# A change to a kernel

A Trainium2 kernel in Tile for eight cores. Each change is traced through the code before it is run; then its result is given, and at the end why.

## The inputs

From the reference program:

~~~python
D_MODEL = 2048
BATCH = 1
SEQ = 512
DEPTH = 1
CTX_LEN = 256
GRID_W = 64
HEAD_DIM = 128
DA_HEADS = 8
DA_HALF = HEAD_DIM // 2
MLA_HEADS = 8
MLA_NOPE = 128
MLA_ROPE = 64
MLA_V = 128
Q_RANK = 384
KV_RANK = 256
ROPE_DIM = 64
ROPE_BASE = 10000.0
D_FF = 5632
CONV_W = 3
N_MOD = 6
EPS = 1e-6
Q_BLOCK = 128
DA_WIDTH = DA_HEADS * HEAD_DIM
MLA_WIDTH = MLA_HEADS * MLA_V
MIX_WIDTH = DA_WIDTH + MLA_WIDTH
MLA_QK = MLA_NOPE + MLA_ROPE
IN_WIDTH = 3 * DA_WIDTH + Q_RANK + KV_RANK + MLA_ROPE
DA_SCALE = 1.0 / math.sqrt(DA_HALF)
MLA_SCALE = 1.0 / math.sqrt(MLA_QK)
kernel_name = "hybrid_diffattn_mla_convffn_dit_layer"
_drawn_inputs = setup_float32
def setup_float32(seed: int = 0) -> dict:
    key = jax.random.key(0)
    ks = jax.random.split(key, 24)
    f32 = jnp.float32
    def nrm(k, shape, fan_in, gain=1.0):
        return (gain * fan_in ** -0.5) * jax.random.normal(k, shape, f32)
    def gain(k, shape):
        return 1.0 + 0.05 * jax.random.normal(k, shape, f32)
    L = DEPTH
    return {
        "x": jax.random.normal(ks[0], (BATCH, SEQ, D_MODEL), f32),
        "c": jax.random.normal(ks[1], (BATCH, D_MODEL), f32),
        "ctx": jax.random.normal(ks[2], (BATCH, CTX_LEN, D_MODEL), f32),
        "c_ctx": jax.random.normal(ks[3], (D_MODEL,), f32),
        "w_ada": nrm(ks[4], (L, D_MODEL, N_MOD * D_MODEL), D_MODEL, 0.5),
        "b_ada": 0.02 * jax.random.normal(ks[5], (L, N_MOD * D_MODEL), f32),
        "norm1_w": gain(ks[6], (L, D_MODEL)),
        "w_in": nrm(ks[7], (L, D_MODEL, IN_WIDTH), D_MODEL),
        "q_norm_w": gain(ks[8], (L, Q_RANK)),
        "kv_norm_w": gain(ks[9], (L, KV_RANK)),
        "w_uq": nrm(ks[10], (L, Q_RANK, MLA_HEADS * MLA_QK), Q_RANK),
        "w_ukv": nrm(ks[11], (L, KV_RANK, MLA_HEADS * (MLA_NOPE + MLA_V)), KV_RANK),
        "lambda_q1": 0.1 * jax.random.normal(ks[12], (L, DA_HALF), f32),
        "lambda_k1": 0.1 * jax.random.normal(ks[13], (L, DA_HALF), f32),
        "lambda_q2": 0.1 * jax.random.normal(ks[14], (L, DA_HALF), f32),
        "lambda_k2": 0.1 * jax.random.normal(ks[15], (L, DA_HALF), f32),
        "subln_w": gain(ks[16], (L, HEAD_DIM)),
        "w_o": nrm(ks[17], (L, MIX_WIDTH, D_MODEL), MIX_WIDTH),
        "norm2_w": gain(ks[18], (L, D_MODEL)),
        "w_up": nrm(ks[19], (L, D_MODEL, 2 * D_FF), D_MODEL),
        "conv_w": nrm(ks[20], (L, CONV_W, D_FF), CONV_W),
        "conv_b": 0.02 * jax.random.normal(ks[21], (L, D_FF), f32),
        "w_down": nrm(ks[22], (L, D_FF, D_MODEL), D_FF),
        "final_w": gain(ks[23], (D_MODEL,)),
    }
def setup_float32(seed=0):
    import zlib
    import numpy as np
    out = dict(_drawn_inputs(seed))
    spreads = {}
    factors = {'norm1_w': 8.0,
     'q_norm_w': 8.0,
     'kv_norm_w': 8.0,
     'w_uq': 3.329,
     'lambda_q1': 7.862,
     'lambda_k1': 3.184,
     'lambda_q2': 64.0,
     'lambda_k2': 7.039,
     'subln_w': 6.104,
     'norm2_w': 3.615,
     'conv_b': 8.0}
    for name, (base, spread) in spreads.items():
        noise = np.random.default_rng([zlib.crc32(name.encode()), seed]).standard_normal(out[name].shape)
        drawn = base * np.exp(spread * noise) if base else spread * noise
        out[name] = __import__('jax').numpy.asarray(drawn.astype(out[name].dtype))
    for name, factor in factors.items():
        out[name] = (out[name] * factor).astype(out[name].dtype)
    return out
def setup_inputs():
    return {k: jnp.asarray(v).astype(jnp.bfloat16) for k, v in setup_float32(0).items()}
~~~

## The kernel

This version passes the check below. Parts that the changes do not touch are left out, as marked.

~~~python
import math
import numpy as np
import concourse.bass as bass
from concourse import mybir
from concourse.masks import make_identity
AF = mybir.ActivationFunctionType
ALU = mybir.AluOpType
AX = mybir.AxisListType
ET = mybir.EngineType
BF = mybir.dt.bfloat16
F32 = mybir.dt.float32
F16 = mybir.dt.float16
# ... lines 13 to 15 left out
KC = 16
EPS = 1e-6
FF = 704
# ... lines 19 to 30 left out
def _rope_tables():
# ... lines 32 to 37 left out
    ang = pos * inv[f][:, None]
    rot = np.zeros((128, 128))
    for m in range(128):
        if (m % 32) < 16:
            rot[m, m + 16] = -1.0
        else:
# ... lines 44 to 72 stand in the diff
        self.ops = []
    def op(self, eng, dur, fn=None, deps=(), acq=(), rel=(), at=0.0, lat=0.2, pri=0.0):
        self.ops.append(fn)
        return dict(eng=eng, dur=dur, fn=fn, deps=[d for d in deps if d is not None], acq=acq, rel=rel, at=at, lat=lat, pri=pri)
    def run(self):
        assert sorted(ORDER) == list(range(len(self.ops)))
# ... lines 79 to 81 left out
def kernel(tc, ins, outs):
# ... lines 83 to 87 left out
    vec_d = nc.dram_tensor("vec_gather", [8, 8, 128], BF)
    with (
        tc.sbuf_pool(name="sb", bufs=1) as sb,
        tc.sbuf_pool(name="wk", bufs=2) as wk,
        tc.psum_pool(name="ps", bufs=1) as ps,
        tc.manual_schedule(engines={ET.PE, ET.DVE, ET.Activation, ET.Pool, ET.SP}),
    ):
        def psA(shape, dt=F32, name="pA"):
            return ps.tile(shape, dt, name=name, tag="A", bufs=4)
        def psS(shape, dt=F32, name="pS"):
            return ps.tile(shape, dt, name=name, tag="S", bufs=2)
        def opened(dsts, sems=1, stream=None, reads=()):
            return tc.collective(
                replica_groups=GROUPS, shared_outs=dsts, shared_ins=reads, sems=sems, stream=stream
            )
        def send(cc, i, dst, src, pat, mode="repeat", **kw):
            red = mode == "reduce"
            inc = cc.remote_dma_broadcast_einops(dst, src, remote_sem=cc.sems[i], **{mode: pat}, **kw)
            cc.wait_inc(cc.sems[i], inc, acquire=[dst], acquire_for_writing=[src] if red else [])
        def exchange(cc, i, dst, src):
            send(cc, i, dst, src, "R (S t) (c f) -> S (t c) R f", "rearrange", sizes={"c": 8})
        loads = []
        def big(dst, src, depth=3):
            i = nc.sync.dma_start(dst, src)
            if len(loads) >= depth:
                tc.add_manual_dep(
                    i.ins,
                    loads[-depth].ins.name,
                    mybir.DependencyInfo(mybir.DependencyClass.Sync, mybir.DependencyReason.DATA),
                    reason="load pacing",
                )
            loads.append(i)
            return i
        def rsqrt(ms, rows):
            r = wk.tile([128, 1], F32, name="nr", bufs=4)
            nc.gpsimd.tensor_tensor(r[0:rows], ms, mhalf[0:rows], op=ALU.pow)
            return r
        def rstd_of(ssq, n, rows, bias=None, scale=1.0):
            ms = wk.tile([128, 1], F32, name="ms", bufs=4)
            bias = epsb[0:rows, 0:1] if bias is None else bias
            nc.scalar.activation(ms[0:rows], ssq, AF.Identity, bias=bias, scale=scale / n)
# ... lines 129 to 137 stand in the diff
        nc.scalar.dma_start(rowsA[16:32, :], ins["c_ctx"].rearrange("(k f) -> k f", f=128))
        nc.scalar.dma_start(xo[64:96, :], ins["ctx"][0, :, :])
        ident = sb.tile([128, 128], BF, name="ident")
        make_identity(nc, ident[:])
        ident16 = sb.tile([128, 128], F16, name="ident16")
        nc.vector.tensor_copy(ident16[:], ident[:])
# ... lines 144 to 151 left out
        nc.sync.dma_start(bada[:], ins["b_ada"].rearrange("o (v n) -> o v n", v=6)[:, :, bass.ds(pid * 256, 256)])
        rowsN = sb.tile([16, 128], BF, name="rowsN")
        nc.scalar.dma_start(rowsN[:], ins["norm1_w"][0, :].rearrange("(k f) -> k f", f=128))
        nc.sync.dma_start(xo[0:64, :], ins["x"][0, bass.ds(pid * 64, 64), :])
        wada1 = []
        for v in range(2):
            t = sb.tile([128, KC, 256], BF, name=f"wada1_{v}", tag="ada", bufs=4)
            for h in range(2):
                big(
                    t[:, h * 8 : h * 8 + 8, :],
                    ins["w_ada"][0, h * 1024 : h * 1024 + 1024, bass.ds(pid * 256 + v * D, 256)].rearrange(
                        "(k p) n -> p k n", p=128
                    ),
                )
            wada1.append(t)
        wqkv = sb.tile([128, KC, 3, 128], BF, name="wqkv", tag="T5")
# ... lines 168 to 182 stand in the diff
            send(cc, i, G[i].rearrange("p r k t -> p r (k t)"), src.rearrange("p k t -> p (k t)"), "R p f -> S p R f")
        thA = sb.tile([32, 128], F32, name="thA")
        nc.scalar.activation(thA[:], rowsA[:], AF.Tanh, scale=0.5)
        siluA = sb.tile([32, 128], F16, name="siluA")
        nc.vector.scalar_tensor_tensor(siluA[:], thA[:], 1.0, rowsA[:], op0=ALU.add, op1=ALU.mult)
        cps = psA([128, 32], F16, name="cps")
        nc.tensor.transpose(cps[:], siluA[:], ident16[0:32, 0:32])
        cT = sb.tile([128, 2, KC], F16, name="cT")
        nc.vector.tensor_scalar(cT[:].rearrange("p q k -> p (q k)"), cps[:], 0.5, None, op0=ALU.mult)
        aps = psA([128, 4, 2], name="aps")
        def ada1_mm(v):
            for j in range(2):
                o = aps[:, v * 2 + j, :]
                for k in range(KC):
# ... lines 197 to 202 left out
        junk = wk.tile([128, D], BF, name="junk", tag="part", bufs=3)
        ssx = sb.tile([128, 2], F32, name="ssx")
        CA = 1152
        nc.scalar.activation(junk[0:96, 0:CA], xo[:, 0:CA], AF.Square, accum_out=ssx[0:96, 0:1])
        nc.vector.scalar_tensor_tensor(
            junk[0:96, CA:D], xo[:, CA:D], 1.0, xo[:, CA:D], op0=ALU.mult, op1=ALU.mult, accum_out=ssx[0:96, 1:2]
        )
        nc.vector.tensor_tensor(ssx[0:96, 0:1], ssx[0:96, 0:1], ssx[0:96, 1:2], op=ALU.add)
        rx = rstd_of(ssx[0:96, 0:1], float(D), 96)
        xn = wk.tile([96, D], F16, name="xn", tag="part", bufs=3)
        xnT = []
# ... lines 214 to 217 left out
        for h in range(2):
            tp = psA([128, 8, 128], F16, name="xtp")
            for k in range(8):
                kk = h * 8 + k
                nc.tensor.transpose(tp[:, k, 0:96], xn[:, kk * 128 : kk * 128 + 128], ident16[0:96, 0:96])
            t = sb.tile([128, 8, 96], F16, name=f"xnT{h}")
            if h == 0:
                nc.vector.tensor_copy(t[:], tp[:, :, 0:96])
            else:
                nc.scalar.copy(t[:], tp[:, :, 0:96])
            xnT.append(t)
# ... lines 229 to 231 left out
        for i, n in enumerate(("lambda_q1", "lambda_k1", "lambda_q2", "lambda_k2")):
            nc.scalar.dma_start(lamv[:, i, :], ins[n][0, :].partition_broadcast(128))
        rowsB = sb.tile([25, 128], BF, name="rowsB")
        nc.vector.memset(rowsB[:], 0.0)
        for r0, r1, w, src in (
            (16, 17, 128, ins["subln_w"][:, :]),
            (17, 22, 128, ins["conv_b"][0, 0:640].rearrange("(k f) -> k f", f=128)),
            (22, 37, 128, ins["conv_w"][0, :, 0:640].rearrange("j (k f) -> j k f", f=128)),
            (37, 38, 64, ins["conv_b"][:, 640:704]),
            (38, 41, 64, ins["conv_w"][0, :, 640:704]),
        ):
            nc.scalar.dma_start(rowsB[r0 - 16:r1 - 16, 0:w], src)
        adaS = sb.tile([128, 8], F32, name="adaS")
        copied = nc.vector.tensor_copy(adaS[:], aps[:].rearrange("p a q -> p (a q)"))
        send_rows(0)
        send(cc, NQ, adaG[:], adaS[:], "R p f -> S p R f")
# ... lines 248 to 269 stand in the diff
        big(wukv[:], ins["w_ukv"][0, :, :].rearrange("(k p) n -> p k n", p=128))
        blk_t = sb.tile([128, 128], F32, name="blk")
        blk = blk_t[:]
        rps = psA([128, 16], BF, name="rps")
        nc.tensor.transpose(rps[:], rowsN[:], ident[0:16, 0:16])
        n1T = sb.tile([128, 16], F32, name="n1T")
        nc.vector.tensor_copy(n1T[:], rps[:])
        adaV = adaG[:].rearrange("p r (v j q) -> p v q r j", v=2, j=2, q=2)
        aM = sb.tile([128, 2, KC], F32, name="aM")
        for q in range(2):
            nc.vector.scalar_tensor_tensor(
                aM[:, q, :].rearrange("p (r j) -> p r j", j=2),
                adaV[:, 1, q],
                1.0,
                n1T[:].rearrange("p (r j) -> p r j", j=2),
                op0=ALU.add,
                op1=ALU.mult,
# ... lines 287 to 293 stand in the diff
            t = sb.tile([128, KC, 256], BF, name=f"wada2_{v}", tag="ada", bufs=4)
            for a, b in ((0, 6), (6, 11), (11, 16)):
                big(
                    t[:, a:b, :],
                    ins["w_ada"][0, a * 128 : b * 128, bass.ds(pid * 256 + (v + 2) * D, 256)].rearrange(
                        "(k p) n -> p k n", p=128
                    ),
                )
            wada2.append(t)
        load_ada(0)
        for i in range(2):
            big(wo[:, i, :], ins["w_o"][0, bass.ds(pid * 128 + i * 1024, 128), :])
# ... lines 306 to 309 left out
        nc.sync.dma_start(
            xr[:],
            ins["x"][0].rearrange("(t r) d -> r t d", t=4)[bass.ds(pid * 16, 16)].rearrange(
# ... lines 313 to 316 left out
        for i, src in enumerate((ins["norm2_w"][0, :], ins["final_w"])):
            v = src.rearrange("(c f) -> c f", f=256)
            nc.sync.dma_start(nb[:, i, :], v.unsqueeze(0).to_broadcast([16, 8, 256]))
        big(blk, blk_d[:, :])
        vb = sb.tile([128, 4, 256], BF, name="vb")
        a2b = sb.tile([128, 256], F32, name="a2b")
        T = {}
        HALF = (slice(0, 64), slice(64, 128))
        plan = Plan()
        PE, DV, AC, PO, SP = "PE", "DVE", "ACT", "POOL", "SP"
        op = plan.op
        def net(deps, rel=(), dma=1.46, pre=0.8, post=0.35):
            a = op(None, pre - 0.2, None, deps)
            return op("NET", dma, None, [a], rel=rel, lat=post)
        def put(key, fn):
# ... lines 332 to 378 stand in the diff
                )
            for i in range(2):
                nc.tensor.transpose(
                    ctp[:, 192 + i * 96 : 288 + i * 96], cN[:, 384 + i * 128 : 512 + i * 128], ident16[0:96, 0:96]
                )
        def c_out():
            ctp = T["ctp"]
            cT2 = T["cT2"] = wk.tile([128, 480], F16, name="cT2", tag="rt", bufs=3)
            nc.vector.memset(cT2[64:128, 384:480], 0.0)
            nc.vector.tensor_copy(cT2[:, 0:384], ctp[:, 0:384])
            nc.vector.tensor_copy(cT2[0:64, 384:480], ctp[0:64, 384:480])
        def c_share():
            send(cc, NQ + 1, GC[:], T["cT2"][:], "R p f -> S p R f")
            first.__exit__(None, None, None)
        hT = sb.tile([128, KC, 768], F16, name="hT", tag="T3")
        kT = sb.tile([128, 768], F16, name="kT")
        V = sb.tile([128, 6, 128], BF, name="V")
        qT = sb.tile([128, 512], F16, name="qT")
        def acc_alloc():
            T["qps"] = psA([128, 512], name="qps")
            T["kps"] = psA([128, 512], name="kps")
            T["vps"] = psS([128, 1024], name="vps")
        def modulate(k):
            for q, (lo, n, o) in enumerate(((0, 64, 0), (64, 32, 512))):
                nc.vector.tensor_scalar(
                    hT[:, k, o : o + 8 * n].rearrange("p (r t) -> p r t", r=8),
                    G[k // KQ][:, :, k % KQ, lo : lo + n],
                    aM[:, q, k : k + 1],
                    sM[:, q, k : k + 1],
                    op0=ALU.mult,
                    op1=ALU.add,
                )
        def qkv_mm(k):
            if k == 0:
                acc_alloc()
            qps, kps, vps = T["qps"], T["kps"], T["vps"]
            st, sp = k == 0, k == KC - 1
            nc.tensor.matmul(qps[:], lhsT=wqkv[:, k, 0, :], rhs=hT[:, k, 0:512], start=st, stop=sp)
            nc.tensor.matmul(kps[:], lhsT=wqkv[:, k, 1, :], rhs=hT[:, k, 0:512], start=st, stop=sp)
# ... lines 418 to 424 stand in the diff
                )
# ... lines 426 to 449 stand in the diff
                nc.tensor.matmul(
                    T["pr" + name][0:rows, :], lhsT=rotT[0:rows, 0:rows], rhs=raw()[0:rows, :], start=True, stop=True
                )
            def mul1():
                rp = wk.tile([128, 2, 512], F16, name="rp", tag="part", bufs=3)
                t1, T["r2" + name] = rp[:, 0], rp[:, 1]
                T["r1" + name] = t1
                if src is None:
                    nc.gpsimd.tensor_tensor(t1[0:rows, :], raw()[0:rows, :], cosT[0:rows, :], op=ALU.mult)
                else:
                    nc.vector.tensor_tensor(t1[0:rows, :], src()[0:rows, :], cosT[0:rows, :], op=ALU.mult)
            def mul2():
                t2 = T["r2" + name]
                nc.vector.tensor_tensor(t2[0:rows, :], T["pr" + name][0:rows, :], sinT[0:rows, :], op=ALU.mult)
            def add():
                nc.vector.tensor_tensor(
                    dst()[0:rows, :], T["r1" + name][0:rows, :], T["r2" + name][0:rows, :], op=ALU.add
                )
            b = op(PO, 1.1, mul1, deps, acq=("part",)) if src is None else op(DV, 0.6, mul1, [first], acq=("part",))
            a = op(PE, 0.27, rot, [*deps, b if src else None], acq=("A",), rel=("A",) if src else (), pri=pri)
            c = op(DV, 0.6, mul2, [a, b], rel=("A",))
            return op(DV, 0.35, add, [b, c], rel=("part", "rt"))
        def rt16(key):
            T[key] = wk.tile([128, 512], F16, name=key, tag="rt", bufs=3)
            return T[key]
        qr_ = op(AC, 0.48, lambda: nc.scalar.activation(rt16("qraw")[:], T["qps"][:], AF.Copy, scale=DA_SCALE), [qkv],
                 acq=("rt",), rel=("A",))
        kr_ = op(AC, 0.48, lambda: nc.scalar.copy(rt16("kraw")[:], T["kps"][:]), [qkv], acq=("rt",))
# ... lines 478 to 564 left out
        for i0, i1 in ((0, 4), (4, 6)):
            a = op(PE, 0.13 * (i1 - i0), lambda i0=i0, i1=i1: vm_mm(i0, i1), ck, acq=("A",))
            vmd.append(
                op(
                    AC,
                    0.13 * (i1 - i0),
                    lambda i0=i0, i1=i1: nc.scalar.copy(
# ... lines 572 to 578 left out
        def soft(key, mms, deps):
            def mm():
                s = T["s", key] = psS([128, 768], name="sc")
                for lo, hi in ((0, 512), (512, 768)):
                    for i, (qa, ka) in enumerate(mms):
                        nc.tensor.matmul(s[:, lo:hi], lhsT=qa, rhs=ka[:, lo:hi], start=i == 0, stop=i == len(mms) - 1)
            def mx():
                nm = T["nm", key] = wk.tile([128, 1], F32, name="nm", bufs=4)
                nc.vector.tensor_reduce(nm[:], T["s", key][:], op=ALU.max, axis=AX.X, negate=True)
            def ex():
                P = T["P", key] = wk.tile([128, 768], BF, name="P", tag="P", bufs=4)
                sm = T["sm", key] = wk.tile([128, 1], F32, name="sm", bufs=8)
                nc.scalar.activation(P[:], T["s", key][:], AF.Exp, bias=T["nm", key][:], scale=1.0, accum_out=sm[:])
            a = op(PE, 0.6 * len(mms), mm, deps, acq=("S", "P")) if mms else deps[0]
            b = op(DV, 0.87, mx, [a])
            return op(AC, 0.88, ex, [b], rel=("S",))
        def flip_ops(key, src, deps):
# ... lines 596 to 602 stand in the diff
            a = op(PE, 0.64, fl, deps, acq=("A",), rel=("Wn",))
            return op(DV, 0.47, fo, [a], acq=("WT",), rel=("A",))
        def da_tile(t):
            q0 = t * 128
            def pair():
                ss = [psS([128, 768], name="sc") for _ in range(2)]
                T["s", ("a", t)], T["s", ("b", t)] = ss
                for lo, hi in ((0, 512), (512, 768)):
                    for s, p in zip(ss, HALF):
                        nc.tensor.matmul(s[:, lo:hi], lhsT=qT[p, q0 : q0 + 128], rhs=kT[p, lo:hi], start=True, stop=True)
            ab = op(PE, 0.45, pair, [qd, kd, kc_], acq=("S", "S", "P", "P"))
            A, B = soft(("a", t), None, [ab]), soft(("b", t), None, [ab])
            def comb():
                s1, s2 = T["sm", ("a", t)], T["sm", ("b", t)]
                cf = wk.tile([128, 1], F32, name="cf")
                nc.vector.reciprocal(cf[:], s2[:])
                nc.vector.scalar_tensor_tensor(cf[:], cf[:], neglam[:], s1[:], op0=ALU.mult, op1=ALU.mult)
                Wc = T["Wc", t] = wk.tile([128, 768], BF, name="Wc", tag="Wn")
                nc.vector.scalar_tensor_tensor(
                    Wc[:], T["P", ("b", t)][:], cf[:], T["P", ("a", t)][:], op0=ALU.mult, op1=ALU.add
                )
# ... lines 624 to 630 stand in the diff
                    nc.tensor.matmul(po[:], lhsT=T["WT", ("d", t)][:, i, :], rhs=V[:, i, :], start=i == 0, stop=i == 5)
            def sq():
                jk = wk.tile([128, 128], BF, name="jk", bufs=1)
                so = wk.tile([128, 1], F32, name="so")
                nc.scalar.activation(jk[:], T["po", t][:], AF.Square, accum_out=so[:])
                ms = T["oms", t] = wk.tile([128, 1], F32, name="ms", bufs=4)
                nc.scalar.activation(ms[:], so[:], AF.Identity, bias=T["e1", t][:], scale=1.0 / 128.0)
            def ob():
                o = T["ob", t] = wk.tile([128, 128], BF, name="ob")
                nc.vector.tensor_scalar(o[:], T["po", t][:], T["ro", t][:], None, op0=ALU.mult)
            def fl():
                T["ot", t] = psA([128, 128], BF, name="ot")
                nc.tensor.transpose(T["ot", t][:], T["ob", t][:], ident[:])
            def out():
                mT = T["md", t] = wk.tile([128, 128], BF, name="mTd", bufs=4)
                nc.scalar.activation(mT[:], T["ot", t][:], AF.Copy, scale=subs[:])
            a = op(PE, 0.64, val, [f, v_], acq=("A",), rel=("WT",))
            a = op(AC, 0.5, sq, [a])
            a = op(PO, 0.5, lambda: T.__setitem__(("ro", t), rsqrt(T["oms", t][:], 128)), [a])
            a = op(DV, 0.27, ob, [a], rel=("A",))
            a = op(PE, 0.08, fl, [a], acq=("A",))
            return op(AC, 0.3, out, [a], rel=("A",))
        def mla_tile(t):
            q0 = t * 128
            A = soft(("m", t), [(qn[:, q0 : q0 + 128], kn), (qr[:, q0 : q0 + 128], kr)], mla_ready)
            def prob():
                r = wk.tile([128, 1], F32, name="rm")
                nc.vector.reciprocal(r[:], T["sm", ("m", t)][:])
# ... lines 659 to 665 stand in the diff
                    nc.tensor.matmul(po[:], lhsT=Vm[:, i, :], rhs=T["WT", ("m", t)][:, i, :], start=i == 0, stop=i == 5)
            def out():
                mT = T["mm", t] = wk.tile([128, 128], BF, name="mTm", bufs=4)
                nc.scalar.copy(mT[:], T["pom", t][:])
            a = op(PE, 0.64, val, [f, *vmd], acq=("A",), rel=("WT",))
            return op(AC, 0.2, out, [a], rel=("A",))
        def project(t, deps):
            ev, last = [], None
            for n in range(4):
                sl = slice(n * 512, n * 512 + 512)
                def mm(n=n, sl=sl):
                    p = T["wo", t, n] = psA([128, 512], name="wops")
                    nc.tensor.matmul(p[:], lhsT=T["md", t][:], rhs=wo[:, 0, sl], start=True, stop=False)
                    nc.tensor.matmul(p[:], lhsT=T["mm", t][:], rhs=wo[:, 1, sl], start=False, stop=True)
                def out(n=n, sl=sl):
                    if n == 0:
                        T["wop", t] = wk.tile([128, D], BF, name="part", tag="part", bufs=3)
                    nc.scalar.copy(T["wop", t][:, sl], T["wo", t, n][:])
                last = op(PE, 0.6, mm, [*deps, last], acq=("A", "part") if n == 0 else ("A",))
                ev.append(op(AC, 0.48, out, [last] + ev[-1:], rel=("A",)))
            a = op(PO, 0.15, lambda: exchange(T["cc2"], t, T["rv"][t], T["wop", t][:]), [*ev, open2])
            return net([a], ("part",))
        def total(key, src, deps, pri=0.0):
            def mm():
                T["sum", key] = psA([128, 256], name="total")
                for r in range(8):
                    nc.tensor.matmul(T["sum", key][:], lhsT=ident[:], rhs=src()[:, r, :], start=r == 0, stop=r == 7)
            def add():
# ... lines 694 to 711 left out
        def ada_ops(vs, dram, at, sp, after=(), pri=0.0):
            n = 2 * len(vs)
            a = None
            for i in range(len(vs)):
                a = op(PE, 0.5, lambda i=i: ada_mm(vs, i), [a], acq=("A",) if i == 0 else (), at=at[i], pri=pri)
            def col():
                T["as", vs] = sb.tile([128, n], BF, name=f"a2s{n}")
                nc.vector.tensor_copy(T["as", vs][:], T["ap", vs][:])
            def fl():
                T["at", vs] = psA([n, 128], BF, name="ada2tp")
                nc.tensor.transpose(T["at", vs][:], T["as", vs][:], ident[:])
            def row():
                T["ar", vs] = sb.tile([n, 128], BF, name=f"a2r{n}")
                nc.vector.tensor_copy(T["ar", vs][:], T["at", vs][:])
            def share():
                with opened([dram[:, :, :]], stream="c") as cc:
                    send(cc, 0, dram[:, :, :], T["ar", vs][:], "R p f -> S R p f")
            def load():
                src = dram[:, :, :].rearrange("r v f -> r (v f)").unsqueeze(0).to_broadcast([16, 8, n * 128])
                nc.sync.dma_start(vb[:, vs[0] : vs[-1] + 1, :].rearrange("p v f -> p (v f)"), src)
            a = op(DV, 0.1, col, [a], rel=("A",), pri=pri)
            b = op(PE, 0.1, fl, [a], acq=("A",), pri=pri)
            b = op(DV, 0.15, row, [b], rel=("A",), pri=pri)
            c = op(PO, 0.8, share, [b, *after])
            b = op(None, 2.0, None, [c])
            sp = op(SP, 0.4, load, [b, sp])
            return a, op(None, 2.3, None, [sp]), sp, c
        X2 = sb.tile([128, 4, 256], F32, name="X2")
        def stats(src, name, deps, pri=0.0):
# ... lines 741 to 746 left out
                nc.tensor.matmul(T["st", name][:], lhsT=blk, rhs=T["ss", name][:], start=True, stop=True)
# ... lines 748 to 756 left out
        def norm2(t, rs, cond):
            x2 = X2[:, t, :]
            def add():
# ... lines 760 to 778 left out
            def share():
                dst = T["GH", t // 2][:, t % 2]
# ... lines 781 to 793 left out
        def up_mm(t, m, deps, a):
            n = 128 if m < 5 else 64
            segs = [(0, wg_, m * 128), (1, wu_, m * 128)] if m < 5 else [(0, wu_, 640)]
            c0 = t * 128
            for i, W, off in segs:
                def mm(i=i, W=W, off=off):
                    if i == 0:
                        T["pgu", t, m] = psA([128, 512], name="pgu")
                    src = T["GH", t // 2][:, t % 2]
# ... lines 803 to 820 left out
        def act(h, m, deps):
            n = 128 if m < 5 else 64
            lo, hi = (0, 255) if h == 0 else (255, 512)
# ... lines 824 to 850 left out
        def down(t, deps, at):
            ts = slice(t * 128, t * 128 + 128)
            ev = []
            for pair in range(2):
# ... lines 855 to 876 left out
                def out(i, pair=pair):
# ... lines 878 to 880 left out
                    dst = T["dnp", t][:, n * 512 : n * 512 + 512]
# ... lines 882 to 890 left out
        def finish(t, y, cond, end):
            hi = 40.0 - 8.0 * t
            def add():
# ... lines 894 to 901 left out
            def share():
                send(T["cc3"], 4 + t, T["og"][:, t], T["fin", t][:], "R p f -> S p R f")
                if t == 2:
                    T["b3"].__exit__(None, None, None)
                    T["b4"] = opened([T["og"][h, 3] for h in HALF], sems=2, stream="b4")
# ... lines 907 to 911 left out
            def store(h=slice(0, 128)):
                dst = out_d[0, t * 128 : t * 128 + 128, :].rearrange("(r t) (c f) -> (t c) r f", r=8, f=256)
# ... lines 914 to 932 left out
        def load_up(c0, c1, ks, i):
            W, off = ((T["wg"], 0), (T["wu"], 5632))[i]
# ... lines 935 to 941 left out
        def up_weights():
            T["wg"] = sb.tile([128, KC, FF], BF, name="wg", tag="T4")
            T["wu"] = sb.tile([128, KC, 768], BF, name="wu", tag="T3")
            load_up(0, 256, (0, 6, 11, 16), 0)
            load_up(0, 256, (0, 6, 11, 16), 1)
        def buffers():
            for h in range(2):
                T["GH", h] = sb.tile([128, 2, 8, 256], BF, name=f"GH{h}", tag="ada", bufs=4)
            T["aT"] = sb.tile([128, 6, 512], BF, name="aT", tag="ada", bufs=4)
# ... lines 951 to 954 left out
        def factors():
            nc.vector.tensor_scalar(vb[:, 3, :], vb[:, 3, :], 0.5, None, op0=ALU.mult)
            nc.vector.scalar_tensor_tensor(a2b[:], vb[:, 2, :], 1.0, nb[:, 0, :], op0=ALU.add, op1=ALU.mult)
        def down_weights():
            T["wd"] = sb.tile([128, 6, D], BF, name="wd", tag="T2")
            for m in range(5):
                big(T["wd"][:, m, :], ins["w_down"][0, m * 128 : m * 128 + 128, :])
            for i in range(2):
                big(T["wd"][i * 64 : i * 64 + 64, 5, :], ins["w_down"][0, 640:704, :])
        wg_, wu_ = (lambda: T["wg"]), (lambda: T["wu"])
        out_d = out
        summed, shared, sent, out_sent = [], [], [], [None]
        def begin2():
            a = sb.tile([128, 2, 8, 256], BF, name="rv0", tag="T2")
            b = sb.tile([128, 2, 8, 256], BF, name="rv1", tag="ada", bufs=4)
            T["rv"] = [a[:, 0], a[:, 1], b[:, 0], b[:, 1]]
            dsts = T["rv"] + [T["GH", t // 2][:, t % 2] for t in range(4)]
            T["b2"] = opened(dsts, sems=8, stream="b2")
            T["cc2"] = T["b2"].__enter__()
        def begin3():
            T["yr"] = sb.tile([128, 4, 8, 256], BF, name="yr", tag="T3")
            T["og"] = sb.tile([128, 4, 8, 256], BF, name="og", tag="T4")
            dsts = [T["yr"][:, t] for t in range(4)] + [T["og"][:, t] for t in range(3)]
# ... lines 978 to 988 stand in the diff
            A = da_tile(t)
            rs = project(t, [M, A])
            GHd.append(norm2(t, rs, cond))
        sp = op(SP, 0.01, down_weights, [sp, *summed[:2]])
        mul, ev = {}, {}
        a = extra = None
        for t in range(4):
# ... lines 996 to 1004 stand in the diff
        open3 = op(PO, 0.8, begin3, [a, *sent])
        pd = None
        ys = []
        for t in range(4):
            deps = [mul[0, m] for m in range(6)] + ([mul[1, m] for m in range(6)] if t else [])
            pd, y = down(t, deps + [pd], 0.0)
            ys.append(y)
        for t in (0, 1, 2, 3):
            finish(t, ys[t], fac, pd)
        plan.run()
~~~

## The check

Each version is built for the chip and then run in the instruction-level simulator with its race detector on. The run must end, and the outputs must be finite and agree with the reference within bounds. A version can fail by a data race, a semaphore race, a deadlock, NaN or inf, wrong values, a read of memory that it has not written, or a refusal by the build. The simulator fills memory that was never written with NaN and refuses most reads of bytes that still belong to an earlier tile. Tile gives a tile its slot at its first write; tiles of one tag take their slots in the order in which the code first writes them, while other ready work may be reordered; a deadlock over slots is found when the kernel is built.

## Change 1, to the kernel above

~~~diff
--- before.py
+++ after.py
@@ -44,29 +44,29 @@
             rot[m, m - 16] = 1.0
     return np.concatenate([np.cos(ang), np.sin(ang), rot.T], axis=1)
 ORDER = [
-    0, 2, 1, 4, 6, 3, 10, 5, 8, 12, 7, 14, 16, 9, 18, 11, 20, 22, 13, 24, 15, 26, 28, 17,
-    30, 32, 19, 34, 36, 21, 38, 40, 42, 23, 44, 46, 25, 48, 83, 50, 27, 52, 54, 29, 56, 58, 31, 60,
-    62, 33, 71, 79, 112, 35, 72, 37, 75, 73, 39, 74, 41, 43, 45, 47, 76, 49, 77, 51, 78, 53, 55, 80,
-    57, 81, 59, 61, 82, 63, 136, 64, 84, 139, 137, 65, 140, 66, 138, 85, 67, 86, 181, 68, 87, 113, 184, 69,
-    70, 182, 185, 141, 183, 186, 142, 226, 99, 90, 88, 106, 143, 229, 91, 92, 227, 89, 104, 230, 95, 93, 96, 105,
-    94, 100, 107, 228, 97, 114, 102, 98, 101, 144, 231, 110, 103, 145, 128, 111, 146, 173, 129, 115, 147, 130, 187, 174,
-    148, 108, 149, 131, 218, 109, 188, 175, 132, 219, 189, 116, 190, 133, 232, 220, 117, 125, 176, 191, 118, 134, 119, 271,
-    192, 135, 120, 233, 150, 221, 126, 152, 121, 151, 274, 154, 153, 156, 272, 155, 193, 222, 157, 177, 122, 194, 223, 158,
-    234, 275, 124, 159, 123, 224, 178, 235, 179, 160, 225, 263, 180, 236, 273, 237, 195, 264, 313, 333, 309, 340, 378, 374,
-    397, 404, 161, 196, 127, 265, 276, 197, 199, 198, 238, 200, 201, 162, 239, 277, 202, 266, 240, 163, 203, 278, 242, 241,
-    204, 164, 243, 279, 165, 205, 244, 166, 280, 246, 245, 281, 167, 267, 247, 206, 282, 268, 248, 249, 168, 269, 169, 308,
-    250, 283, 270, 207, 284, 170, 171, 285, 208, 287, 172, 251, 286, 209, 288, 289, 291, 290, 310, 292, 210, 252, 293, 317,
-    354, 321, 368, 330, 361, 325, 382, 347, 411, 386, 394, 390, 418, 432, 425, 211, 311, 294, 253, 212, 295, 254, 329, 312,
-    314, 255, 256, 213, 315, 296, 318, 316, 319, 257, 297, 258, 322, 320, 259, 298, 214, 260, 299, 261, 323, 215, 300, 216,
-    301, 262, 326, 324, 217, 327, 302, 303, 331, 328, 304, 305, 334, 306, 332, 307, 335, 341, 336, 337, 342, 338, 348, 343,
-    339, 344, 349, 355, 345, 350, 346, 356, 351, 362, 357, 352, 358, 363, 353, 359, 369, 364, 360, 365, 375, 370, 371, 376,
-    366, 367, 379, 372, 377, 373, 380, 383, 381, 384, 387, 385, 388, 391, 389, 392, 395, 393, 398, 396, 399, 405, 400, 401,
-    406, 402, 412, 407, 403, 413, 408, 419, 414, 409, 415, 420, 410, 416, 439, 421, 417, 422, 440, 423, 441, 424, 426, 442,
-    443, 427, 433, 428, 429, 444, 434, 438, 435, 430, 445, 431, 436, 437, 446, 447, 448, 452, 449, 450, 453, 451, 454, 457,
-    455, 491, 458, 492, 459, 465, 460, 456, 493, 461, 494, 466, 495, 462, 496, 463, 467, 497, 464, 470, 468, 498, 499, 469,
-    471, 500, 504, 472, 478, 473, 501, 505, 502, 479, 474, 506, 503, 475, 476, 480, 483, 481, 477, 482, 484, 485, 517, 486,
-    487, 488, 507, 518, 489, 508, 490, 519, 509, 520, 521, 510, 522, 530, 511, 523, 512, 524, 531, 513, 525, 532, 533, 526,
-    534, 514, 535, 515, 536, 527, 516, 537, 538, 539, 541, 528, 540, 542, 543, 529, 544, 545, 546,
+    0, 3, 1, 2, 6, 9, 4, 7, 12, 10, 5, 15, 18, 13, 16, 21, 19, 8, 24, 27, 22, 30, 25, 28,
+    33, 11, 31, 36, 34, 14, 39, 42, 37, 40, 45, 43, 17, 46, 20, 48, 49, 23, 50, 51, 26, 73, 52, 29,
+    32, 53, 35, 54, 38, 55, 41, 44, 56, 47, 57, 58, 103, 61, 69, 102, 59, 74, 62, 75, 66, 65, 60, 63,
+    70, 76, 64, 77, 71, 72, 67, 68, 78, 89, 80, 96, 81, 126, 79, 92, 127, 85, 104, 93, 82, 129, 128, 97,
+    94, 83, 130, 90, 84, 100, 95, 171, 131, 91, 98, 101, 105, 99, 86, 172, 132, 133, 173, 87, 134, 88, 135, 106,
+    174, 118, 136, 107, 115, 175, 108, 137, 109, 119, 138, 110, 139, 163, 176, 116, 120, 111, 121, 177, 164, 122, 112, 114,
+    178, 208, 113, 165, 123, 166, 124, 209, 167, 125, 117, 140, 210, 303, 323, 330, 299, 368, 394, 364, 387, 168, 179, 142,
+    141, 211, 144, 180, 146, 143, 181, 216, 145, 169, 182, 147, 212, 219, 183, 170, 148, 184, 149, 213, 185, 220, 217, 187,
+    150, 186, 214, 218, 189, 191, 215, 188, 221, 151, 190, 192, 253, 152, 193, 194, 222, 254, 153, 195, 154, 223, 255, 155,
+    224, 156, 261, 256, 225, 196, 157, 226, 227, 257, 298, 197, 228, 158, 315, 320, 401, 307, 337, 344, 311, 351, 358, 380,
+    376, 372, 384, 408, 415, 422, 229, 159, 198, 230, 262, 160, 199, 231, 161, 232, 200, 263, 264, 234, 201, 162, 236, 258,
+    233, 319, 202, 265, 259, 300, 260, 235, 266, 237, 203, 301, 238, 204, 239, 267, 205, 302, 240, 304, 206, 268, 269, 207,
+    305, 270, 241, 271, 308, 306, 309, 242, 272, 312, 243, 310, 244, 313, 245, 246, 273, 316, 274, 247, 314, 317, 321, 318,
+    275, 322, 324, 276, 277, 325, 278, 248, 331, 326, 249, 327, 250, 279, 251, 332, 280, 252, 328, 281, 333, 329, 338, 282,
+    334, 283, 339, 284, 335, 285, 345, 336, 340, 341, 346, 286, 342, 352, 347, 353, 287, 359, 354, 343, 288, 355, 365, 360,
+    361, 289, 356, 366, 290, 362, 357, 291, 369, 367, 363, 292, 370, 348, 293, 373, 371, 294, 349, 374, 295, 350, 296, 377,
+    297, 375, 378, 381, 379, 382, 385, 383, 388, 386, 389, 395, 390, 391, 396, 392, 402, 397, 393, 403, 398, 409, 404, 399,
+    405, 410, 400, 406, 416, 411, 407, 429, 412, 413, 417, 414, 430, 418, 419, 423, 420, 431, 424, 428, 421, 434, 432, 425,
+    435, 433, 426, 427, 436, 437, 438, 442, 439, 440, 443, 441, 444, 447, 445, 481, 448, 449, 482, 455, 450, 451, 483, 446,
+    484, 456, 485, 452, 486, 453, 457, 487, 454, 460, 458, 488, 489, 459, 461, 490, 494, 462, 468, 463, 491, 495, 492, 469,
+    464, 493, 496, 465, 466, 497, 470, 498, 473, 471, 467, 499, 472, 474, 500, 501, 502, 475, 507, 503, 476, 477, 478, 508,
+    479, 504, 480, 509, 505, 510, 511, 506, 512, 520, 513, 514, 515, 521, 516, 522, 523, 524, 525, 517, 526, 518, 527, 528,
+    519, 529, 531, 530, 532, 533, 534, 535, 536,
 ]
 class Plan:
     def __init__(self):
@@ -129,9 +129,7 @@
             return rsqrt(ms[0:rows], rows)
         xo_t = wk.tile([128, D], BF, name="xo", tag="part", bufs=3)
         xo = xo_t[0:96]
-        wc = sb.tile([128, KC, FF], BF, name="wc", tag="T2")
-        def load_c(k0, k1):
-            big(wc[:, k0:k1, :], ins["w_in"][0, k0 * 128 : k1 * 128, 3072:3776].rearrange("(k p) n -> p k n", p=128))
+        wc = sb.tile([128, KC, 88], BF, name="wc", tag="T2")
         rowsA = sb.tile([32, 128], BF, name="rowsA")
         pid = nc.sync.partition_id()
         nc.scalar.dma_start(rowsA[0:16, :], ins["c"][0, :].rearrange("(k f) -> k f", f=128))
@@ -168,15 +166,17 @@
         def load_qkv(k):
             src = ins["w_in"][0, k * 128 : (k + 1) * 128, 0:3072].rearrange("p (s n) -> p s n", s=3)
             return big(wqkv[:, k, :, :], src[:, :, bass.ds(pid * 128, 128)], depth=5)
-        for k in range(4):
-            load_qkv(k)
+        for a in (0, 8):
+            src = ins["w_in"][0, a * 128 : (a + 8) * 128, bass.ds(pid * 88 + 3072, 88)]
+            big(wc[:, a : a + 8, :], src.rearrange("(k p) n -> p k n", p=128))
         NQ = 4
         KQ = KC // NQ
         G_t = sb.tile([128, NQ, 8, KQ, 96], F16, name="G", tag="T4")
         G = [G_t[:, i] for i in range(NQ)]
         adaG = sb.tile([128, 8, 8], F32, name="adaG")
         GC = sb.tile([128, 8, 480], F16, name="GC", tag="ada", bufs=4)
-        first = opened([*G, adaG[:], GC[:]], sems=NQ + 2)
+        CX = sb.tile([96, 8, 88], F16, name="CX")
+        first = opened([*G, adaG[:], GC[:], CX[:]], sems=NQ + 3)
         cc = first.__enter__()
         def send_rows(i):
             src = xnT[i // 2][:, (i % 2) * KQ : (i % 2) * KQ + KQ, :]
@@ -248,22 +248,19 @@
         for i in range(1, NQ):
             send_rows(i)
         tc.add_manual_dep(
-            load_qkv(4).ins,
+            load_qkv(0).ins,
             copied.ins.name,
             mybir.DependencyInfo(mybir.DependencyClass.Sync, mybir.DependencyReason.DATA),
             reason="load pacing",
         )
-        for k in range(5, KC):
+        for k in range(1, KC):
             load_qkv(k)
         cst = sb.tile([128, 1152], F16, name="cst")
         big(cst[:], cst_d[:, :])
         cosT, sinT, rotT = cst[:, 0:512], cst[:, 512:1024], cst[:, 1024:1152]
         lnb = wk.tile([96, 640], BF, name="lnb", tag="Wn")
-        for r in range(8):
-            load_c(2 * r, 2 * r + 2)
-            if r == 4:
-                nc.sync.dma_start(lnb[:, 0:384], ins["q_norm_w"][0, :].partition_broadcast(96))
-                nc.sync.dma_start(lnb[:, 384:640], ins["kv_norm_w"][0, :].partition_broadcast(96))
+        nc.sync.dma_start(lnb[:, 0:384], ins["q_norm_w"][0, :].partition_broadcast(96))
+        nc.sync.dma_start(lnb[:, 384:640], ins["kv_norm_w"][0, :].partition_broadcast(96))
         wuq = sb.tile([128, 3, 192], BF, name="wuq")
         big(wuq[:], ins["w_uq"][0, :, :].rearrange("(k p) n -> p k n", p=128))
         wukv = sb.tile([128, 2, 256], BF, name="wukv")
@@ -287,7 +284,6 @@
             )
         sM = sb.tile([128, 2, KC], F32, name="sM")
         nc.gpsimd.tensor_copy(sM[:].rearrange("p q (r j) -> p q r j", j=2), adaV[:, 0])
-        hO = sb.tile([128, KC, 96], F16, name="hO", tag="T6")
         wo = sb.tile([128, 2, D], BF, name="wo")
         wada2 = []
         def load_ada(v):
@@ -332,47 +328,50 @@
             def run():
                 T[key] = fn()
             return run
-        def own_mod(k):
-            for q, (lo, n) in enumerate(((0, 64), (64, 32))):
-                nc.vector.tensor_scalar(
-                    hO[:, k, lo : lo + n],
-                    xnT[k // 8][:, k % 8, lo : lo + n],
-                    aM[:, q, k : k + 1],
-                    sM[:, q, k : k + 1],
-                    op0=ALU.mult,
-                    op1=ALU.add,
-                )
+        def hcols(k, i):
+            if i < 4:
+                return hT[:, k, 0:512].rearrange("p (r i t) -> p i r t", i=4, t=16)[:, i]
+            return hT[:, k, 512:768].rearrange("p (r i t) -> p i r t", i=2, t=16)[:, i - 4]
         def c_mm(k):
             if k == 0:
-                T["c0"], T["c1"] = psA([96, 384], name="cps0"), psA([96, 320], name="cps1")
-            st, sp = k == 0, k == KC - 1
-            nc.tensor.matmul(T["c0"][:], lhsT=hO[:, k, :], rhs=wc[:, k, 0:384], start=st, stop=sp)
-            nc.tensor.matmul(T["c1"][:], lhsT=hO[:, k, :], rhs=wc[:, k, 384:704], start=st, stop=sp)
+                T["cx"] = psS([128, 2, 512], name="cxps")
+            for i in range(6):
+                o = T["cx"][:, i // 3, i % 3 * 88 : i % 3 * 88 + 88]
+                nc.tensor.matmul(
+                    o, lhsT=hcols(k, i), rhs=wc[:, k, :], start=k == 0 and i % 3 == 0, stop=k == KC - 1 and i % 3 == 2
+                )
+        cS = sb.tile([128, 6, 88], F16, name="cS")
+        def c_copy(i):
+            src = T["cx"][:, i, 0:264]
+            dst = cS[:, i * 3 : i * 3 + 3, :].rearrange("p i f -> p (i f)")
+            (nc.vector.tensor_copy if i else nc.scalar.copy)(dst, src)
+        def c_rows():
+            send(cc, NQ + 2, CX[:], cS[:], "R (S t) i f -> S (i t) R f", "rearrange")
+        CXf = CX[:].rearrange("p r f -> p (r f)")
         def c_stats():
             junk2 = wk.tile([128, 640], BF, name="junk2", tag="P", bufs=4)
             ssc = sb.tile([128, 2], F32, name="ssc")
-            nc.scalar.activation(junk2[0:96, 0:384], T["c0"][:], AF.Square, accum_out=ssc[0:96, 0:1])
-            nc.scalar.activation(junk2[0:96, 384:640], T["c1"][:, 0:256], AF.Square, accum_out=ssc[0:96, 1:2])
+            nc.scalar.activation(junk2[0:96, 0:384], CXf[:, 0:384], AF.Square, accum_out=ssc[0:96, 0:1])
+            nc.scalar.activation(junk2[0:96, 384:640], CXf[:, 384:640], AF.Square, accum_out=ssc[0:96, 1:2])
             msc = T["msc"] = wk.tile([128, 2], F32, name="msc", bufs=1)
             nc.scalar.activation(msc[0:96, 0:1], ssc[0:96, 0:1], AF.Identity, bias=epsb[0:96, 1:2], scale=192.0 / 384.0)
             nc.scalar.activation(msc[0:96, 1:2], ssc[0:96, 1:2], AF.Identity, bias=epsb[0:96, 0:1], scale=1.0 / 256.0)
-            cN = T["cN"] = sb.tile([96, 704], F16, name="cN", tag="T6")
-            nc.scalar.copy(cN[:, 640:704], T["c1"][:, 256:320])
+            T["cN"] = sb.tile([96, 640], F16, name="cN", tag="T6")
         def c_rstd():
             rc = T["rc"] = wk.tile([128, 2], F32, name="rc", bufs=1)
             nc.gpsimd.tensor_tensor(rc[0:96], T["msc"][0:96], mhalf[0:96].to_broadcast([96, 2]), op=ALU.pow)
         def c_norm():
             rc, cN = T["rc"], T["cN"]
             nc.vector.scalar_tensor_tensor(
-                cN[:, 0:384], T["c0"][:], rc[0:96, 0:1], lnb[:, 0:384], op0=ALU.mult, op1=ALU.mult
+                cN[:, 0:384], CXf[:, 0:384], rc[0:96, 0:1], lnb[:, 0:384], op0=ALU.mult, op1=ALU.mult
             )
             nc.vector.scalar_tensor_tensor(
-                cN[:, 384:640], T["c1"][:, 0:256], rc[0:96, 1:2], lnb[:, 384:640], op0=ALU.mult, op1=ALU.mult
+                cN[:, 384:640], CXf[:, 384:640], rc[0:96, 1:2], lnb[:, 384:640], op0=ALU.mult, op1=ALU.mult
             )
         def c_flip():
             ctp, cN = psA([128, 512], F16, name="ctp"), T["cN"]
             T["ctp"] = ctp
-            nc.tensor.transpose(ctp[0:64, 384:480], cN[:, 640:704], ident16[0:96, 0:96])
+            nc.tensor.transpose(ctp[0:64, 384:480], CXf[:, 640:704], ident16[0:96, 0:96])
             for i in range(3):
                 nc.tensor.transpose(
                     ctp[:, i * 64 : i * 64 + 64], cN[0:64, i * 128 : i * 128 + 128], ident16[0:64, 0:64]
@@ -418,7 +417,7 @@
             for i in range(6):
                 nc.tensor.matmul(
                     vps[:, i * 128 : i * 128 + 128],
-                    lhsT=hT[:, k, i * 128 : i * 128 + 128],
+                    lhsT=hcols(k, i),
                     rhs=wqkv[:, k, 2, :],
                     start=st and i in (0, 4),
                     stop=sp and i == 3,
@@ -426,24 +425,24 @@
             nc.tensor.matmul(vps[:, 768:1024], lhsT=wqkv[:, k, 1, :], rhs=hT[:, k, 512:768], start=False, stop=sp)
         T0 = 32.0
         arrive = (24.0, 26.6, 29.0, 32.0)
-        wq = lambda k: 24.0 if k < 9 else 32.2 + 0.9 * (k - 9)
-        prev = None
+        wq = lambda k: 24.5 + 0.9 * k
+        prev = a = None
         for k in range(KC):
             m = op(DV, 0.58, lambda k=k: modulate(k), at=arrive[k // 4], pri=20.0)
+            a = op(PE, 0.27, lambda k=k: c_mm(k), [m, a], acq=("S",) if k == 0 else (), at=24.0, pri=60.0)
             prev = op(PE, 1.05, lambda k=k: qkv_mm(k), [m, prev], acq=("A", "A", "S") if k == 0 else (), at=wq(k), pri=20.0)
         qkv = prev
-        a = None
-        own = []
-        for k in range(KC):
-            own.append(op(DV, 0.2, lambda k=k: own_mod(k), at=34.0 + 0.5 * k, pri=10.0))
-            a = op(PE, 0.38, lambda k=k: c_mm(k), [own[k], a, qkv], acq=("A", "A") if k == 0 else (), at=41.0 + 1.1 * (k // 2), pri=10.0)
-        a = op(AC, 1.35, c_stats, [a], pri=30.0)
+        b = op(AC, 0.35, lambda: c_copy(0), [a], pri=30.0)
+        a = op(DV, 0.35, lambda: c_copy(1), [a, b], rel=("S",), pri=30.0)
+        a = op(PO, 0.15, c_rows, [a, b], pri=30.0)
+        a = net([a])
+        a = op(AC, 1.3, c_stats, [a], pri=30.0)
         rcd = op(PO, 0.7, c_rstd, [a], pri=30.0)
-        a = op(DV, 0.95, c_norm, [rcd], rel=("A", "A"), pri=30.0)
+        a = op(DV, 0.95, c_norm, [rcd], pri=30.0)
         a = op(PE, 0.5, c_flip, [a], acq=("A",), pri=30.0)
         a = op(DV, 0.45, c_out, [a], acq=("rt",), rel=("A",), pri=30.0)
         a = op(PO, 0.2, c_share, [a], pri=30.0)
-        gc = op(None, 4.0, None, [a], rel=("rt",))
+        gc = net([a], ("rt",), dma=2.4)
         def rope_ops(name, rows, raw, dst, deps, src=None, first=None, pri=0.0):
             def rot():
                 T["pr" + name] = psA([128, 512], name="ropeps")
@@ -596,7 +595,7 @@
             def fl():
                 tp = T["tp", key] = psA([128, 6, 128], BF, name="ptp")
                 for i in range(6):
-                    nc.tensor.transpose(tp[:, i, :], src()[:, i * 128 : i * 128 + 128], ident[:])
+                    nc.tensor.transpose(tp[:, i, :], src(i), ident[:])
             def fo():
                 WT = T["WT", key] = wk.tile([128, 6, 128], BF, name="WT", tag="WT")
                 nc.vector.tensor_copy(WT[:], T["tp", key][:])
@@ -624,7 +623,11 @@
                 e1 = T["e1", t] = wk.tile([128, 1], F32, name="e1", bufs=4)
                 nc.vector.tensor_scalar(e1[:], s1[:], s1[:], EPS, op0=ALU.mult, op1=ALU.mult)
             c = op(DV, 1.5, comb, [A, B, lam], acq=("Wn",), rel=("P", "P"))
-            f = flip_ops(("d", t), lambda: T["Wc", t], [c])
+            def cols(i):
+                if i < 4:
+                    return T["Wc", t][:, 0:512].rearrange("p (r i t) -> p i r t", i=4, t=16)[:, i]
+                return T["Wc", t][:, 512:768].rearrange("p (r i t) -> p i r t", i=2, t=16)[:, i - 4]
+            f = flip_ops(("d", t), cols, [c])
             def val():
                 po = T["po", t] = psA([128, 128], name="po")
                 for i in range(6):
@@ -659,7 +662,7 @@
                 Pm = T["Pm", t] = wk.tile([128, 768], BF, name="Pm", tag="Wn")
                 nc.vector.tensor_scalar(Pm[:], T["P", ("m", t)][:], r[:], None, op0=ALU.mult)
             c = op(DV, 0.6, prob, [A], acq=("Wn",), rel=("P",))
-            f = flip_ops(("m", t), lambda: T["Pm", t], [c])
+            f = flip_ops(("m", t), lambda i: T["Pm", t][:, i * 128 : i * 128 + 128], [c])
             def val():
                 po = T["pom", t] = psA([128, 128], name="pom")
                 for i in range(6):
@@ -978,11 +981,11 @@
             T["b3"] = opened(dsts, sems=7, stream="b3")
             T["cc3"] = T["b3"].__enter__()
         sp = op(SP, 0.01, up_weights, [qkv])
-        am, cond, sp, shr = ada_ops((0, 1, 2, 3), vec_d, (54.0, 63.0, 66.2, 69.4), sp, pri=30.0)
+        am, cond, sp, shr = ada_ops((0, 1, 2, 3), vec_d, (46.0, 53.0, 56.2, 59.4), sp, pri=30.0)
         sp = op(SP, 0.01, lambda: [load_up(256, FF, (0, 3, 6, 9, 12, 16), i) for i in (0, 1)], [sp])
         bufs = op(DV, 0.05, buffers, [qkv, am, *vmd, krd, qrd, krc, qnd, kn0, kn1], pri=5.0)
         open2 = op(PO, 0.8, begin2, [bufs, shr], pri=10.0)
-        fac = op(DV, 0.55, factors, [cond], at=78.0, pri=10.0)
+        fac = op(DV, 0.55, factors, [cond], at=66.0, pri=10.0)
         GHd = []
         for t in range(4):
             M = mla_tile(t)
@@ -996,9 +999,9 @@
             for m in range(6):
                 if t == 0 and m == 5:
                     extra = op(
-                        PO, 1.0, lambda: nc.gpsimd.tensor_copy(T["wu"][:, :, 704:768], T["wg"][:, :, 640:704]), [bufs], at=92.0
+                        PO, 1.0, lambda: nc.gpsimd.tensor_copy(T["wu"][:, :, 704:768], T["wg"][:, :, 640:704]), [bufs], at=84.0
                     )
-                W = op(None, 0.0, None, [], at=77.5 if m < 2 else 90.5)
+                W = op(None, 0.0, None, [], at=68.0 if m < 2 else 81.0)
                 a, ev[t, m] = up_mm(t, m, [GHd[t], bufs, W] + ([extra] if m == 5 else []), a)
                 if t % 2:
                     mul[t // 2, m] = act(t // 2, m, [ev[t - 1, m], ev[t, m]])
~~~

### Trace

**Step 1. Inventory.**
- ORDER: 547 entries become 537.
- `wc`: [128,16,704] becomes [128,16,88], tag T2, loaded per core from `pid * 88 + 3072`. The `load_c` loop is gone.
- `load_qkv(0..3)` no longer run early; `load_qkv(0)` carries the dependency on `copied`.
- New `CX` [96,8,88] is a shared output; `sems=NQ + 3`.
- `hO` and `own_mod` are removed. `c_mm` now reads `hT` through `hcols` and writes one S-tagged PSUM tile, `cx`.
- New `cS`, `c_copy`, `c_rows`, `CXf`; `c_stats`, `c_norm`, `c_flip` read `CXf`; `cN` shrinks to 640 columns.
- `vps` uses `hcols(k, i)` as stationary.
- Op graph: `c_mm` joins the modulate/qkv loop; copies, send and `net` are added.
- `flip_ops` calls `src(i)`; `da_tile` passes permuted `cols`.
- Some `at=` times change.

**Step 2. Does ORDER match the op count and the dependencies?** Sixteen `own_mod` ops go, two copies, `c_rows` and a two-op `net` come in (+5), and `gc` grows from one op to two (+1). 547 − 16 + 5 + 1 = 537, so the indices run 0 to 536, as the list ends. Numbering: modulate 3k, `c_mm` 3k+1, qkv 3k+2, then 48 and 49 copies, 50 rows, 51 and 52 net, 53 stats, 54 rstd, 55 norm, 56 flip, 57 out, 58 share, 59 and 60 gc, 61 `qr_`. The list begins 0, 3, 1, 2, 6, 9, 4, 7; later it has 45, 43, 17, 46, 20, 48, 49, 23, 50, 51, 26, 73, 52. Each modulate precedes its readers, and 48 follows 46. Op 47 comes before 61. Later ops shift by exactly 10 (old 83 is new 73). Dependencies of ops in omitted lines cannot be checked.

**Step 3. PSUM for `cx`.** [128,2,512] fp32 is 4 KiB, two banks. A holds 4 × 1 bank and S 2 × 2 banks: 8 in total. `i` = 0, 1, 2 go to bank 0 at columns 0, 88, 176; `i` = 3, 4, 5 to bank 1. At k=0 only i=0 and i=3 carry `start`. Would the second group's first write add to stale data? The Trainium skill's PSUM page says `first_mm` clears the bits of the whole bank and a later matmul overwrites where the bit is clear, so i=1 and i=2 overwrite at disjoint columns. At k=7 all six accumulate; at k=15 the stops are at i=2 and i=5. `vps` is another tile in its own two banks. Copies read `[:, i, 0:264]`, exactly 3 × 88 written columns; ACT takes bank 0 and DVE bank 1, after op 46.

**Step 4. S and A slots.** The first S writes are `cx` (op 1) and then `vps` (op 2). The next S tiles are scores, which need `cx` released by the copies and `vps` by its evacuation. The copies need only op 46, on PE ahead of all later score tiles. `c_flip` (56) precedes qkv op 47 on PE, so PE waits there for the remote exchange. Could that close a cycle? The exchange needs every core's op 46, sent by op 50; both precede op 56 in the same list on every core, and neither needs op 47. For A, `qps` and `kps` stay held and `ctp` takes a third slot, where two more tiles used to be held. No cycle appears.

**Step 5. Token permutation into `CX`.** `hT` columns 0..511 are r·64 + local row. `hcols(k, i)` takes r·64 + i·16 + t in order (r, t), so output partition = r·16 + t. For i=5 it takes 512 + r·32 + 16 + t, local ctx row 16 + t. The send `"R (S t) i f -> S (i t) R f"` gives core S row i·16 + t: i=3, t=15 lands on 63; i=4, t=0 on 64; i=5, t=15 on 95. That is the original 64 + 32 split. Sizes: S=8 gives t=16, and i=6 comes from `cS`, so no `sizes` argument is missing. Chunk R holds columns 3072 + 88R; R=7 ends at 3776 = IN_WIDTH. `CXf` is therefore the full 704 columns in order.

**Step 6. The send's partition stepping.** The destination (i t) has the source's free dim outside its partition dim, unlike `exchange`, whose (t c) keeps t outermost on both sides. The Trainium skill's DMA page warns that a non-leading dim that steps whole partitions mis-addresses. One copy in t, i, f order would step 16 partitions in destination dim 1; one copy per i would be plain on both sides. How `remote_dma_broadcast_einops` splits this is not printed, so it remains a risk and not a finding.

**Step 7. Semaphores and reads of `CX`.** There are sends 0..3, `adaG` on 4, `GC` on 5 and `CX` on 6, with 7 semaphores and one use each. `cc.wait_inc(..., acquire=[dst])` makes `c_stats` wait on the arrival. `first.__exit__` remains in `c_share`, op 58, after op 50 on Pool. `cS` is never rewritten.

**Step 8. The latent chain.** `c_stats` squares `CXf[:, 0:384]` and `384:640`; `cN` is first written in `c_norm`, both halves, and its slices in `c_flip` stop at 512 + 128 = 640. The rope part transposes `CXf[:, 640:704]`, [96,64] F16, into `ctp[0:64, 384:480]` F16 with `ident16`. `c_norm` has two SBUF inputs starting at partition 0. The unnormalised latent is now rounded to F16: values of tens fit, with relative error near 5e-4, finer than the bf16 elsewhere.

**Step 9. V and the DA weights.** `V[:, i, :]` now has keys in (r, t) order within i. `kT` and `Wc` columns stay natural, and `cols(i)` picks r·64 + i·16 + t, then 512 + r·32 + (i−4)·16 + t, the same order. So `po` sums matching keys. `Vm` and `Pm` keep 128-column blocks. `t` is a function parameter in both callers, so closures bind rightly. The stationary is now a [128,8,16] pattern: partition from dim 0, 128 elements, two free dims, which a 4-D operand can encode. Whether the builder's `transpose` accepts a 3-D `in_` is not shown.

**Step 10. Loads and memory.** Both `wc` loads are paced behind the `wada1` loads. `load_qkv(0)` waits on `copied`, whose weights and rows were queued earlier, so SP cannot block itself. All 16 k are loaded, `range(1, KC)` after 0. T2's largest printed user is `wd`, 24576 B, unchanged. `CX` and `cS` add 1408 + 1056 B; T6 falls from 3072 to 1280 B on its printed users: +672 B net, small. `wu` reuses T3 after `hT`; Tile orders it behind the new `c_mm` reads as well.

**Step 11. Weighing.** No printed line yields a certain fault: indices, permutation, flags, semaphores and order all agree. The riskiest new access is the send into `CX`; row order (i t) with `acquire=[dst]` closes its meaning and its wait, and only the unseen splitting of that transfer stays open. Next comes the 3-D `in_` of the transpose, a possible refusal. The forecast is a pass.

Verdict before the run: it passes the check (chance of passing: 82 in 100).

### Result

The version was refused by the build.

~~~text
AssertionError: matmul: the stationary operand (lhsT) lowers to [[12288, 128], [64, 8], [1, 16]], which must be a [K, M] pattern with exactly one free dimension (got 3 dims including the partition dim); slice or rearrange lhsT so its free dims merge (the compiler back end: "RHS AP can only have one free dimension")
~~~

## Trying a fix

The message refuses a stationary operand with two free dims. `[12288, 128]` is the partition step of `hT` (16 × 768), and `[64, 8], [1, 16]` are r and t from `hcols`, for i below 4. They cannot merge: 16 steps of 1 do not reach 64. The change put `hcols` into `c_mm` and the `vps` matmul; `c_mm(0)` comes first. Step 9 judged this pattern encodable. `cols` gives the transpose of `Wc` the same pattern, and its data is stationary too, as out = in.T @ identity. A repair needs one uniform step that still leaves 16 partitions per core. Taking x tokens 4m + i and context tokens 2m + i − 4 does so, without relaying `hT`. Partition 16r + t then holds local row 4t + i or 2t + i − 4, so `CX` needs (t i) order, in two sends.

~~~diff
--- before.py
+++ after.py
@@ -177,5 +177,5 @@
         GC = sb.tile([128, 8, 480], F16, name="GC", tag="ada", bufs=4)
         CX = sb.tile([96, 8, 88], F16, name="CX")
-        first = opened([*G, adaG[:], GC[:], CX[:]], sems=NQ + 3)
+        first = opened([*G, adaG[:], GC[:], CX[0:64], CX[64:96]], sems=NQ + 4)
         cc = first.__enter__()
         def send_rows(i):
@@ -331,6 +331,6 @@
         def hcols(k, i):
             if i < 4:
-                return hT[:, k, 0:512].rearrange("p (r i t) -> p i r t", i=4, t=16)[:, i]
-            return hT[:, k, 512:768].rearrange("p (r i t) -> p i r t", i=2, t=16)[:, i - 4]
+                return hT[:, k, 0:512].rearrange("p (m i) -> p i m", i=4)[:, i]
+            return hT[:, k, 512:768].rearrange("p (m i) -> p i m", i=2)[:, i - 4]
         def c_mm(k):
             if k == 0:
@@ -347,5 +347,6 @@
             (nc.vector.tensor_copy if i else nc.scalar.copy)(dst, src)
         def c_rows():
-            send(cc, NQ + 2, CX[:], cS[:], "R (S t) i f -> S (i t) R f", "rearrange")
+            send(cc, NQ + 2, CX[0:64], cS[:, 0:4, :], "R (S t) i f -> S (t i) R f", "rearrange")
+            send(cc, NQ + 3, CX[64:96], cS[:, 4:6, :], "R (S t) i f -> S (t i) R f", "rearrange")
         CXf = CX[:].rearrange("p r f -> p (r f)")
         def c_stats():
@@ -626,6 +627,6 @@
             def cols(i):
                 if i < 4:
-                    return T["Wc", t][:, 0:512].rearrange("p (r i t) -> p i r t", i=4, t=16)[:, i]
-                return T["Wc", t][:, 512:768].rearrange("p (r i t) -> p i r t", i=2, t=16)[:, i - 4]
+                    return T["Wc", t][:, 0:512].rearrange("p (m i) -> p i m", i=4)[:, i]
+                return T["Wc", t][:, 512:768].rearrange("p (m i) -> p i m", i=2)[:, i - 4]
             f = flip_ops(("d", t), cols, [c])
             def val():
~~~

Every `hcols` and `cols` operand becomes 128 partitions by one free dim of 128, step 4 or 2. V rows and `Wc` columns pick the same keys, and the latent rows arrive in natural order. The two sends follow the (t c) form of `exchange`, with separately shared partition ranges and one semaphore each, eight in all. Open are the eighth semaphore, the splitting of the 64- and 32-partition sends, and any fault that the refusal hid. A pass is likelier than not. Chance of passing: 76 in 100.

The patched version was refused by the build.

~~~text
ValueError: Not enough space for pool "wk" with 43.5625 kb per partition, max_allocated=0 in MemoryType.SB. There was 42.71875 kb per partition left
Pool allocated at kernel.py:91
~~~

### A second try, on top of the first

The run shows the first fault gone: no operand is refused, and a space fault that it hid now shows. The pool `wk` wants 43.5625 kb per partition, and 42.71875 kb is left beside `sb`: 0.84375 kb, 864 bytes, too little. The change caused it. It gave `sb` two tiles of their own: `CX`, 8 × 88 × 2 = 1408 bytes, and `cS`, 6 × 88 × 2 = 1056. `T6` fell from 3072 to 1280 on its printed users, but likely holds a larger left-out one; step 10 called the growth small and never set it against the room left. A repair must free 864 bytes. `cS` is dead once its sends have read it, and `cN` is first written only in `c_norm`, after `CX` has arrived, so `cS` can share `T6` and give back 1056 bytes without narrowing any value.

~~~diff
--- before.py
+++ after.py
@@ -341,5 +341,5 @@
                     o, lhsT=hcols(k, i), rhs=wc[:, k, :], start=k == 0 and i % 3 == 0, stop=k == KC - 1 and i % 3 == 2
                 )
-        cS = sb.tile([128, 6, 88], F16, name="cS")
+        cS = sb.tile([128, 6, 88], F16, name="cS", tag="T6")
         def c_copy(i):
             src = T["cx"][:, i, 0:264]
~~~

`cS` fits under the 1280 bytes of `cN`, so the slot does not grow: 1056 bytes freed against 864 missing leave 192. The new wait, of `cN` for the local reads of `cS`, closes no cycle, because the sends come before `c_norm` and need nothing from it. The risks are a left-out `T6` user whose turn this alters, and faults in the sends, slots or values that the build has not yet reached. A pass stays likelier. Chance of passing: 73 in 100.

The patched version passed the check.

The run confirms the two cures together: one-free-dim operands with (t i) row order, and `cS` in `T6`. Neither was tested alone in a passing run, and the patched version was not run on a chip. The patch cures both faults and keeps all parts of the change. It gives up the single send for two sends and an eighth semaphore, and makes `cN` wait until `cS` has been read. Which left-out tile is the larger `T6` user is not printed, but the numbers call for one: the kernel before the change fitted, so `sb` grew by at least the 864 bytes that were missing, and `T6` fell by at most 1600 of the 1792 bytes counted.

## Why change 1 failed

The deciding rule comes from the build's own message: a matmul's stationary operand takes partitions and exactly one free dimension. Before the change the `vps` matmuls used `hT[:, k, i * 128 : i * 128 + 128]` and `c_mm` used `hO[:, k, :]`, both contiguous.

The second rule is the build's too: the pools must fit a partition together. Before the change `sb` held neither `CX` nor `cS`, and `wk` fitted.

On a chip. The build refuses this version, so no program exists and nothing reaches a chip.

The trace in hindsight. Step 9 went wrong. It met the operand, "The stationary is now a [128,8,16] pattern: partition from dim 0, 128 elements, two free dims, which a 4-D operand can encode", and took the general 4-D encoding for the stationary operand's rule. The steps could be read from the code, and the printed `lhsT` operands of the kernel before the change have a single free dim, but the rule itself needed knowledge of the builder's check. Step 11 then ranked the transpose's 3-D `in_` as the possible refusal and passed over the same pattern in the matmuls. Whether the transpose alone would be refused was not run; the patched version changes `cols` too.

Step 6 left open the send to `"S (i t) R f"`. The patched version uses `(t i)` in two sends, so whether the old form would have worked is not run.

Step 10 ended at "+672 B net, small", counted on the printed users of `T6`, without knowing how much room was left. The figure was itself too low: a kernel that fitted before cannot come out 864 bytes short after a growth of 672, so the fall of `T6` to 1280 B was false once the left-out lines are counted. The first try kept that allocation, and its run came out 864 bytes short. The printed lines could not give the room left, but they did show two new `sb` tiles, and that `cS` is done before `cN` is first written.

To carry over. When a change feeds a rearranged or strided slice to a matmul as `lhsT`, write out its [step, count] pairs and check that the free dims merge into one; an access pattern that suits other operands is not evidence for the stationary one. When it also adds tiles, a small net growth is no proof of fit while the room left is unknown: look for a slot whose earlier user is finished.
